# A change to a kernel

A Trainium2 kernel in raw Bass. Each change is traced through the code before it is run; then its result is given, and at the end why.

## The inputs

From the reference program:

~~~python
D_MODEL = 1024
BATCH = 1
SEQ = 256
DEPTH = 2
N_MIXERS = 2
N_POOL_LAYERS = (DEPTH + 1) // 2
N_ATTN_LAYERS = DEPTH // 2
POOL_WINDOWS = (2, 4, 8, 16)
POOL_GROUPS = len(POOL_WINDOWS)
POOL_CH = D_MODEL // POOL_GROUPS
ATTN_PATTERNS = ((128, 1), (512, 4), (2048, 16))
N_ATTN_GROUPS = len(ATTN_PATTERNS)
HEAD_DIM = 64
N_HEADS = D_MODEL // HEAD_DIM
Q_BLOCK = 128
N_EXPERTS = 64
TOP_K = 8
N_EXPERT_GROUPS = 8
TOPK_GROUPS = 4
D_EXPERT = 256
D_SHARED = 256
ROUTED_SCALE = 2.5
EXPERT_ROWS = 256
ALPHA = (2 * DEPTH) ** 0.25
BETA = (8 * DEPTH) ** -0.25
LN_EPS = 1e-5
kernel_name = "hybrid_pool_dilated_attn_moe_deepnorm"
F32 = jnp.float32
_drawn_inputs = setup_inputs
def setup_inputs(seed: int = 0) -> dict:
    key = jax.random.key(seed)
    ks = jax.random.split(key, 22)
    D = D_MODEL
    def nrm(k, shape, std):
        return jax.random.normal(k, shape, F32) * std
    return {
        "x": nrm(ks[0], (BATCH, SEQ, D), 1.0),
        "c": nrm(ks[1], (BATCH, D), 1.0),
        "ada_w": nrm(ks[2], (DEPTH, D, 6 * D), 0.2 * D ** -0.5),
        "ada_b": nrm(ks[3], (DEPTH, 6 * D), 0.02),
        "pool_w_in": nrm(ks[4], (N_POOL_LAYERS, D, D), D ** -0.5),
        "pool_w_grp": nrm(ks[5], (N_POOL_LAYERS, POOL_GROUPS, POOL_CH, POOL_CH), POOL_CH ** -0.5),
        "pool_scale": 1.0 + nrm(ks[6], (N_POOL_LAYERS, D), 0.1),
        "pool_w_out": nrm(ks[7], (N_POOL_LAYERS, D, D), BETA * D ** -0.5),
        "attn_w_in": nrm(ks[8], (N_ATTN_LAYERS, D, N_ATTN_GROUPS * 3 * D), D ** -0.5),
        "attn_w_out": nrm(ks[9], (N_ATTN_LAYERS, D, D), BETA * D ** -0.5),
        "ln1_g": 1.0 + nrm(ks[10], (DEPTH, D), 0.05),
        "ln1_b": nrm(ks[11], (DEPTH, D), 0.02),
        "router_w": nrm(ks[12], (DEPTH, D, N_EXPERTS), D ** -0.5),
        "router_b": nrm(ks[13], (DEPTH, N_EXPERTS), 0.01),
        "exp_w_gu": nrm(ks[14], (DEPTH, N_EXPERTS, D, 2 * D_EXPERT), D ** -0.5),
        "exp_w_down": nrm(ks[15], (DEPTH, N_EXPERTS, D_EXPERT, D), BETA * D_EXPERT ** -0.5),
        "sh_w_gu": nrm(ks[16], (DEPTH, D, 2 * D_SHARED), D ** -0.5),
        "sh_w_down": nrm(ks[17], (DEPTH, D_SHARED, D), BETA * D_SHARED ** -0.5),
        "ln2_g": 1.0 + nrm(ks[18], (DEPTH, D), 0.05),
        "ln2_b": nrm(ks[19], (DEPTH, D), 0.02),
    }
def setup_inputs(seed=0):
    import zlib
    import numpy as np
    out = dict(_drawn_inputs(seed))
    spreads = {}
    factors = {}
    for name, (base, spread) in spreads.items():
        noise = np.random.default_rng([zlib.crc32(name.encode()), seed]).standard_normal(out[name].shape)
        drawn = base * np.exp(spread * noise) if base else spread * noise
        out[name] = __import__('jax').numpy.asarray(drawn.astype(out[name].dtype))
    for name, factor in factors.items():
        out[name] = (out[name] * factor).astype(out[name].dtype)
    return out
~~~

## The kernel

This version passes the check below. Parts that the changes do not touch are left out, as marked.

~~~python
import math
from contextlib import ExitStack
import numpy as np
import concourse.bass as bass
from concourse import mybir
F32 = mybir.dt.float32
F32R = mybir.dt.float32r
BF16 = mybir.dt.bfloat16
I32 = mybir.dt.int32
ALU = mybir.AluOpType
ACT = mybir.ActivationFunctionType
AX = mybir.AxisListType
P = 128
D = 1024
KD = D // P
T = 256
TT = T // P
LAYERS = 2
MODS = 6
SH1, SC1, G2, G1, SH2, SC2 = range(MODS)
SOURCE = {SH1: 0, SC1: 1, G1: 2, SH2: 3, SC2: 4, G2: 5}
POOL_WINDOWS = (2, 4, 8, 16)
NG = 3
DILATIONS = (1, 4, 16)
STEPS = (128, 128, 128)
HD = 64
HEADS = 16
HB = 4
BATCHES = HEADS // HB
BCOL = HB * HD
E = 64
TOPK = 8
EG = 8
TOPG = 4
HID = 256
KH = HID // P
ROUTED_SCALE = 2.5
SLOTS = 64
QUAD = 4
NQ = E // QUAD
OCT = 2 * QUAD
NO = E // OCT
ALPHA = (2 * LAYERS) ** 0.25
EPS = 1e-5
HALF = 512
UNIT = 2048
UNITS = 12
OUTSIDE = 1e30
C_ID, C_TRI, C_SLOT, C_LOW = 0, 128, 256, 320
C_SEL, C_ONE, C_TOKEN_OF_ROW, C_TOKEN = 384, 385, 386, 388
C_WORDS = C_TOKEN + T
SLOT_COLS = 3 * 8 + 2
COL_COND, COL_POOL, COL_BIAS, COL_NORM = 0, 8, 16, 80
COL_WORDS = 128
ADA_SLICES = 2 * MODS * LAYERS
ON_PE = (10, 11, 12, 13, 14, 15)
QUARTERS = 4
QCOL = D // QUARTERS
ON_DVE = (4, 5, 6, 7, 8, 9, 16, 17, 18, 19, 20, 21, 22, 23)
# ... lines 60 to 78 left out
    for it in range(TT):
# ... lines 80 to 88 left out
def slope(g, h):
    n = NG * HEADS
    return float(np.float32(2.0) ** np.float32(-8.0 * (g * HEADS + h + 1) / n))
class Steps:
    def __init__(self, engine, sem):
        self.engine, self.sem, self.n = engine, sem, 0
    def __call__(self, instruction):
        instruction.then_inc(self.sem, 1)
        self.n += 1
        return instruction
    def settle(self):
        self.engine.wait_ge(self.sem, self.n)
def build(nc, a, out):
    ctx = ExitStack()
    with ctx:
        def sb(name, shape, dt=F32):
            return ctx.enter_context(nc.sbuf_tensor(name, shape, dt))
        def sem(name):
            return ctx.enter_context(nc.semaphore(name))
        arena = (nc.sbuf_base + 31) // 32 * 32
        W = sb("weights", [P, UNITS * UNIT])
        M = sb("phase_memory", [P, 12288])
# ... lines 111 to 155 left out
        PS = ctx.enter_context(nc.psum_tensor("psum", [P, 8, HALF], F32))
        ident = cst[:, C_ID:C_ID + P]
        trib, onesb = (cbf[:, n * P:(n + 1) * P] for n in range(2))
        BGU, BD, BG = 4, 5, 7
        def phase(name, byte, shape, dt=F32):
            return nc.alloc_sbuf_tensor_at(name, shape, dt, offset=arena + 4 * UNITS * UNIT + byte)
        def in_route(name, n, shape, dt=F32):
            return nc.alloc_sbuf_tensor_at(name, shape, dt, offset=at_route + 4 * TT * E * n)
# ... lines 164 to 169 left out
        def in_weights(name, unit, shape, dt=F32, byte=0):
            return nc.alloc_sbuf_tensor_at(name, shape, dt, offset=arena + 4 * UNIT * unit + byte)
# ... lines 172 to 182 left out
        HT = phase("hidden_T", 43008, [P, KH, P])
        PT = phase("slots_T", 44032, [P, T], F32R)
# ... lines 185 to 202 left out
        def units(u0, n):
            return W[:, u0 * UNIT:(u0 + n) * UNIT]
# ... lines 205 to 207 left out
        def ada_half(n):
            return n % 2 if ada_slice[n][1] in (G1, G2) else 1 - n % 4 // 2 if 6 <= n < 10 else n % 4 // 2
# ... lines 210 to 216 left out
        def loaded(n):
            return ada_in[ada_place[n]], 16 * ada_place[:n + 1].count(ada_place[n])
        def sum_bank(n):
            return 3 if n >= 17 else 2 if n == 16 else (6, 7, 4, 5)[n - 12] if n >= 12 else 6 + n % 2
        def bank_read(n):
            return n if n >= 16 else 0 if n < 2 else min(n - 1, 12)
        def sums(n):
            return acc[:, n % 2, :] if n >= 16 or n % 4 < 2 or n in (10, 11) else more_sums[:, n % 4 - 2, :]
        def sums_free(n):
            return max(16, n - 1) if n >= 16 else n - 1 if n in (10, 11) else max(4, n - 3)
        def stage_of(n):
            L, kind = ada_slice[n]
            return 2 * L + (kind in (SC2, SH2))
        def quarter_w(i, q):
            return units((0, 1, 4, 5)[q] + 2 * i, 1).rearrange("p (k n) -> p k n", k=KD)
        def shift_bank(q):
            return 6 if q else 5
        def quarter_sums(i, q):
            return acc[:, i, q % 2 * QCOL:(q % 2 + 1) * QCOL]
# ... lines 236 to 238 left out
        def gu_w(s, k):
            return units(6 * (s // 2) + 2 * (k // 4) + s % 2, 1)[:, k % 4 * HALF:(k % 4 + 1) * HALF]
        def dn_w(s):
            return units(6 * (s // 2) + 4 + s % 2, 1).rearrange("p (k n) -> p k n", k=KH)
        FIRST_ORDER = (0, 1, 2, 3, 4, 5, 7, 6)
        def gu_half(n, h):
            return units(6 * n + 2 * h, 2)
        def dn_pair(n):
            return units(6 * n + 4, 2)
        RAW = 4
        RAW_UNITS = (9, 8, None, 10)
        SLICES = 9 * BATCHES + 4
        def slice_w(n):
            if RAW_UNITS[n % RAW] is None:
                return raw_extra[:, :, :]
            return units(RAW_UNITS[n % RAW], 1).rearrange("p (k n) -> p k n", k=KD)
        def proj_banks(n):
            return slice(4 + 2 * (n % 2), 6 + 2 * (n % 2))
        def is_query(n):
            return n < 9 * BATCHES and n % 9 % 3 == 0
# ... lines 259 to 288 left out
        raw_in = [sem(f"slice_in{n}") for n in range(RAW)]
        w_hi, w_lo = sem("slice_high"), sem("slice_low")
        dist_in = sem("dist_in")
        proj_mm, proj_high, proj_copied = sem("proj_mm"), sem("proj_high"), sem("proj_copied")
# ... lines 293 to 319 left out
        def bc_t(v):
            return v[:, None, :].broadcast_to([P, TT, v.shape[-1]])
        FIRST = (BG, BD + 1, BD, BGU)
# ... lines 323 to 332 left out
        def scores_late(h):
            return h % HB == HB - 1 and h // HB < BATCHES - 2
        def out_of_head(h):
            return {HEADS - 5: (0, 1), HEADS - 4: (2, 3), HEADS - 3: (4, 5), HEADS - 2: (6,)}.get(h, ())
        def place(h):
            return h // HB, h % HB // 2, h % 2
        def gemv_of_head(h):
            return (18 + h // 2, h % 2) if h < 10 else (ADA_SLICES - 1, h % 2) if 12 <= h < 14 else None
        def sum_of_head(h):
            return 17 + h // 2 if h % 2 == 0 and 2 <= h <= 10 else ADA_SLICES - 1 if h == HEADS - 2 else None
        def mixer_bank(n, t):
            return ((4, 0), (0, 2), (6, 4), (0, 2))[n][t]
        def hT_bank(m, t):
            return (None, (2, 4), (0, 2), (2, 0))[m][t]
        def shared_bank(L, t):
            return 2 + t
        def hT_chunk(m, t, k):
            return PS[:, hT_bank(m, t) + k // 4, k % 4 * P:(k % 4 + 1) * P]
        def u_bank(half, t):
            return 2 + 2 * half + t
        def z_bank(g):
            return (1, 3, 0, 2)[g]
        def y1_bank(g):
            return (4, 5, 1, 3)[g]
        def tokens_in(v, ks, t):
            return v[:, ks].rearrange("p k (r i) -> p k r i", r=4)[:, :, :, t * 32:(t + 1) * 32]
        def o_in(v, h):
            hb, pair, it = place(h)
            return in_order(v, 2 * hb + pair)[:, 2 * it:2 * it + 2]
        def o_out():
            return PS[:, 2, 0:P].rearrange("p (r i) -> p r i", r=2)
        def tokens_out(t, ks):
            return tmp[:, t, ks.start * P:ks.stop * P].rearrange("p (k r i) -> p k r i", k=4, r=4)
        def in_order(v, k):
            return v[:, k].rearrange("p (i r) -> p r i", r=4)
        def gain(engine, ops, step, n, tiles=range(TT)):
            engine.wait_ge(lnp_in, 32 * (n + 1))
            if n < 3:
                engine.wait_ge(hT_mm, 4 * n + 8)
            if n in (0, 2):
                engine.wait_ge(hi_ready, TT * (n // 2 + 1))
                engine.wait_ge(lo_ready, TT * (n // 2 + 1))
            for t in tiles:
                engine.wait_ge(norm_ready, TT * n + t + 1)
                step(ops.tensor_tensor(x[:, t], x[:, t], lnp[:, 0], ALU.mult))
                step.settle()
                ops.tensor_tensor(x[:, t], x[:, t], lnp[:, 1], ALU.add).then_inc(x_ready[t], 1)
            for t in tiles:
                engine.wait_ge(x_ready[t], n + 1)
        def slice_lower(ops, n):
            ops.tensor_tensor(wr[n % 3][:, 1], slice_w(n), wr[n % 3][:, 0].bitcast(F32), ALU.subtract).then_inc(w_lo, 1)
        @block.sync
        def _(sp):
            def load_ada(n):
                L, s = ada_slice[n]
                sp.dma_start(ada_w(n)[:, :, :] if ada_place[n] in ("S", "X") else ada_w(n), a["ada_w"][L, SOURCE[s], ada_half(n)]).then_inc(loaded(n)[0], 16)
# ... lines 389 to 410 left out
            def shared(L):
                sp.dma_start(shared_gu, a["sh_w_gu"][L].rearrange("(p k) n -> p k n", k=KD)).then_inc(shw_in, 16)
                sp.dma_start(dn_w(3), a["sh_w_down"][L].rearrange("(p k) n -> p k n", k=KH)).then_inc(shw_in, 16)
# ... lines 414 to 417 left out
                def load_gu(n, h):
                    j = slice(h * 2 * UNIT, (h + 1) * 2 * UNIT)
                    sp.dma_start(gu_half(n, h), gu_all[:, n, j]).then_inc(lo.gu_in[n][h], 16)
                def load_dn(e):
                    j = slice(e % 2 * UNIT, (e % 2 + 1) * UNIT)
                    sp.dma_start(dn_pair(e // 2)[:, j], dn_all[:, e // 2, j]).then_inc(lo.dn_in[e // 2], 16)
                def load_first_pair():
                    for h in range(2):
                        load_gu(0, h)
                    sp.dma_start(dn_pair(0), dn_all[:, 0]).then_inc(lo.dn_in[0], 16)
# ... lines 428 to 459 left out
                nw = sp.value_load(waves[0:1, 0:1], min_val=1, max_val=T // SLOTS)
                with sp.If(nw > 1):
                    with sp.Fori(1, nw) as w:
                        with sp.Fori(0, NQ) as q:
                            load_quad(q * 2, w * (2 * NQ) + q * 2)
                return nw
            nw = experts(0)
            def load_slice(n):
                if n < 9 * BATCHES:
                    src = a["attn_w_in"][n % 9, n // 9]
                else:
                    src = a["attn_w_out"][n - 9 * BATCHES]
                sp.dma_start(slice_w(n), src.rearrange("p (k n) -> p k n", k=KD)).then_inc(raw_in[n % RAW], 16)
            GEMV_LOADS = (9, 13, 19, 24, 28, 33, 39)
            pairs = sp.snap(nw * (E // 2))
            before_last = sp.value_load(waves[0:1, 1:2], min_val=E // 2 - 1, max_val=T // SLOTS * (E // 2) - 1)
            halves_before = sp.value_load(waves[0:1, 2:3], min_val=E - 2, max_val=T // SLOTS * E - 2)
            halves = sp.snap(nw * E)
            sp.wait_ge(loops[0].gu_mm, before_last)
            load_ada(12)
            load_ada(13)
            sp.wait_ge(loops[0].dn_mm, halves_before)
            load_ada(14)
            sp.wait_ge(loops[0].gu_mm, pairs)
            load_slice(0)
            load_ada(15)
            load_slice(1)
            sp.wait_ge(loops[0].dn_mm, halves)
            load_slice(3)
            sp.wait_ge(y_read, 2 * TT + 1)
            load_slice(2)
            sp.dma_start(distT[:, :, :], a["dist"].rearrange("p (t n) -> p t n", t=TT)).then_inc(dist_in, 16)
            load_ada(16)
            for n in range(RAW, SLICES):
                if n in GEMV_LOADS:
                    m = 17 + GEMV_LOADS.index(n)
                    sp.wait_ge(ada_acc, m - 10)
                    load_ada(m)
                sp.wait_ge(w_lo, n - RAW + 1)
                load_slice(n)
            sp.wait_ge(w_lo, SLICES)
            sp.wait_ge(o_ready, HEADS)
            shared(1)
            sp.wait_ge(y_ready, 4 * TT)
            experts(1)
            for t in range(TT):
                sp.wait_ge(x_ready[t], 3)
            for i, name in enumerate(("ln2_g", "ln2_b")):
                sp.dma_start(lnp[:, i, :], a[name][1][None, :].broadcast_to([P, D])).then_inc(last_norm_in, 16)
            sp.wait_ge(x_done, 1)
            sp.dma_start(out[0, 0:P, :], x[:, 0, :]).then_inc(out_done, 16)
            for half in range(2):
                c = slice(half * HALF, (half + 1) * HALF)
                sp.wait_ge(x_done, half + 2)
                sp.dma_start(out[0, P:, c], x[:, 1, c]).then_inc(out_done, 16)
            sp.wait_ge(out_done, 48)
        @block.gpsimd
        def _(pool):
            step = Steps(pool, pool_steps)
            G = nc.gpsimd
            def load_norm(n):
                L, s = n // 2, n % 2
                for i, name in enumerate((f"ln{s + 1}_g", f"ln{s + 1}_b")):
                    pool.dma_start(lnp[:, i, :], a[name][L][None, :].broadcast_to([P, D])).then_inc(lnp_in, 16)
            def load_router(L):
                pool.dma_start(rw[:, :, :], a["router_w"][L].rearrange("(p k) e -> p k e", k=KD)).then_inc(rw_in, 16)
            def load_router_bias(L):
                pool.dma_start(rb[:, :], a["router_b"][L][None, :].broadcast_to([P, E])).then_inc(rb_in, 16)
            def load_gate(L, i):
                row = (2, 5)[i]
                pool.dma_start(gate[:, i, :], a["ada_b"][L][None, row * D:(row + 1) * D].broadcast_to([P, D])).then_inc(gate_in[i], 16)
            pool.wait_ge(scale_mm, 4)
            load_gate(0, 0)
            pool.wait_ge(wout_in[1], 16)
            load_router(0)
            load_router_bias(0)
            load_gate(0, 1)
            load_norm(0)
            def shared_hidden(L):
                for t in range(TT):
                    pool.wait_ge(sh_silu, TT * L + t + 1)
                    G.tensor_tensor(hsh[:, t], hsh[:, t], sgs[:, t], ALU.mult).then_inc(sh_h, 1)
            def first_values(L):
                lo = loops[L]
                if L == 0:
                    pool.wait_ge(ada_mm, 1)
                    pool.wait_ge(norm_ready, TT)
                else:
                    pool.wait_ge(norm_ready, TT * 2 + TT)
                G.memset(yw[:, :, :].bitcast(F32), 0.0).then_inc(lo.yl, 1)
                G.memset(PT[:, :].bitcast(F32), 0.0).then_inc(lo.PT, 1)
            first_values(0)
            shared_hidden(0)
            pool.wait_ge(loops[0].h, 3)
            gain(pool, G, step, 0)
            pool.wait_ge(y_read, 4 * TT)
            load_gate(1, 0)
            pool.wait_ge(proj_copied, 1)
            load_norm(1)
            load_gate(1, 1)
            pool.wait_ge(sel_used, 1)
            load_router_bias(1)
            gain(pool, G, step, 1)
            load_norm(2)
            pool.wait_ge(o_ready, HEADS)
            load_router(1)
            first_values(1)
            shared_hidden(1)
            pool.wait_ge(loops[1].h, 3)
            gain(pool, G, step, 2)
        @block.scalar
        def _(act):
            copy = nc.scalar.copy
            act.wait_ge(cols_in, 16)
            nc.scalar.activation(csil[:, :], cols[:, COL_COND:COL_COND + KD], ACT.Silu).then_inc(cond_ready, 1)
            def ada_copy(n):
                act.wait_ge(ada_mm, ON_PE.index(n) + 1)
                if sums_free(n):
                    act.wait_ge(sum_mm, sums_free(n))
                copy(sums(n), PS[:, sum_bank(n), :]).then_inc(ada_copied, 1)
            def modulated(m, t, half, mms):
                act.wait_ge(hT_mm, mms)
                for k in range(4 * half, 4 * half + 4):
                    last = nc.scalar.activation(hT[:, k, t * P:(t + 1) * P], hT_chunk(m, t, k), ACT.Identity,
                                                bias=shiftc[:, m, k:k + 1], scale=scale[:, m, k:k + 1])
                last.then_inc(hT_act, 1)
            for q in range(QUARTERS):
                act.wait_ge(scale_mm, q + 1)
                if q >= 2:
                    act.wait_ge(sum_mm, q - 1)
                copy(quarter_sums(0, q), PS[:, 6, 0:QCOL]).then_inc(quarter_copied, 1)
                if q < 2:
                    act.wait_ge(shift_mm, q + 1)
                    copy(quarter_sums(1, q), PS[:, shift_bank(q), QCOL:2 * QCOL]).then_inc(quarter_copied, 1)
                act.wait_ge(sum_read, q + 1)
                act.wait_ge(hT_mm, q + 1)
                for k in (2 * q, 2 * q + 1):
                    last = nc.scalar.activation(hT[:, k, 0:P], PS[:, 0, k % 2 * P:(k % 2 + 1) * P], ACT.Identity,
                                                bias=shiftc[:, 0, k:k + 1], scale=scale[:, 0, k:k + 1])
                last.then_inc((hq_act, hT_act)[q % 2], 1)
            for half in range(2):
                for t in range(TT):
                    act.wait_ge(u_mm, 2 * half + t + 1)
                    copy(u[:, t, half * HALF:(half + 1) * HALF], PS[:, u_bank(half, t), :]).then_inc(u_act, 1)
            for g in range(4):
                act.wait_ge(z_mm, g + 1)
                copy(zT[:, 2 * g:2 * g + 2, :], PS[:, z_bank(g), :].rearrange("p (k t) -> p k t", k=2)).then_inc(z_act, 1)
            for k in range(KD):
                act.wait_ge(y1_mm, k // 2 + 1)
                nc.scalar.activation(y1T[:, k, :], PS[:, y1_bank(k // 2), (k % 2) * T:(k % 2 + 1) * T], ACT.Copy,
                                     scale=cols[:, COL_POOL + k:COL_POOL + k + 1]).then_inc(y1_act, 1)
            def load_sqrt():
                nc.scalar.activation(unused[:, :], cst[:, C_ONE:C_ONE + 1], ACT.Sqrt)
            def norm(n, tiles=range(TT)):
                for t in tiles:
                    deviation_root(n, t)
                    normalised(n, t)
            def deviation_root(n, t):
                act.wait_ge(var_ready, TT * n + t + 1)
                nc.scalar.activation(rstd[:, t:t + 1], mv[:, t, 1:2], ACT.Sqrt).then_inc(dev_ready, 1)
            def normalised(n, t):
                act.wait_ge(stat_ready, TT * n + t + 1)
                nc.scalar.activation(x[:, t, :], tmp[:, t, :], ACT.Identity, bias=shift[:, t:t + 1],
                                     scale=rstd[:, t:t + 1]).then_inc(norm_ready, 1)
            def moe(L):
                lo = loops[L]
                m = 2 * L + 1
                def slots_act(b, k, bank):
                    return nc.scalar.activation(XgT[b][:, k, :], PS[:, bank, :], ACT.Identity,
                                                bias=shiftc[:, m, k:k + 1], scale=scale[:, m, k:k + 1])
                def high(t):
                    copy(hfs[:, 0, t], x[:, t].rearrange("p (q k) -> p k q", k=KD)).then_inc(hi_ready, 1)
                def shared_parts(t):
                    act.wait_ge(sh_gu, TT * L + t + 1)
                    copy(hsh[:, t], PS[:, shared_bank(L, t), HID:2 * HID])
                    nc.scalar.activation(sgs[:, t], PS[:, shared_bank(L, t), 0:HID], ACT.Silu).then_inc(sh_silu, 1)
                def shared_T(t):
                    act.wait_ge(sh_T, TT * L + t + 1)
                    copy(HTs[:, :, t * P:(t + 1) * P], PS[:, 2, :].rearrange("p (k t) -> p k t", k=KH)[:, :, t * P:(t + 1) * P]).then_inc(sh_HT, 1)
                def sigmoid():
                    act.wait_ge(logits_mm, L + 1)
                    nc.scalar.activation(score[:, :, :], PS[:, BGU, T:T + TT * E].rearrange("p (t e) -> p t e", t=TT), ACT.Sigmoid).then_inc(sig_ready, 1)
                load_sqrt()
                if L == 0:
                    norm(0, (0,))
                    act.wait_ge(sum_read, 8)
                    modulated(m, 0, 0, 4 * m + 1)
                    norm(0, (1,))
                    act.wait_ge(norm_ready, 2)
                    high(0)
                    modulated(m, 1, 0, 4 * m + 3)
# ... lines 651 to 689 left out
                def first_octet(w):
                    for k in (1, 3, 5, 7):
                        act.wait_ge(lo.fill, w * (KD * NO) + FIRST_ORDER.index(k) + 1)
                        slots_act(0, k, FIRST[k % 4]).then_inc(lo.copy_act, 1)
# ... lines 694 to 703 left out
            def slice_high(n):
                if n < SLICES:
                    act.wait_ge(raw_in[n % RAW], 16 * (n // RAW + 1))
                    if n >= 3:
                        act.wait_ge(proj_mm, n - 2)
                    copy(wr[n % 3][:, 0], slice_w(n)).then_inc(w_hi, 1)
            load_sqrt()
            ada_copy(12)
# ... lines 712 to 740 left out
            def mixed_high(b):
                act.wait_ge(o_ready, HB * (b + 1))
                copy(hThi[:, 2 * b:2 * b + 2], mixedT[:, 2 * b:2 * b + 2]).then_inc(hT_act, 1)
# ... lines 744 to 778 left out
        def _(dve):
            step = Steps(dve, dve_steps)
            V = nc.vector
# ... lines 782 to 804 left out
            def ada_final(n):
                dve.wait_ge(sum_mm, n + 1)
                L, kind = ada_slice[n]
                half = ada_half(n)
                if kind in (G1, G2):
                    i = 0 if kind == G1 else 1
                    dve.wait_ge(gate_in[i], 16 * (L + 1))
                    g = gate[:, i, half * HALF:(half + 1) * HALF]
                    V.scalar_tensor_tensor(g, PS[:, sum_bank(n), :], 1.0, g, ALU.add, ALU.add).then_inc(sum_read, 1)
                    return
                m = stage_of(n)
                ks = slice(4 * half, 4 * half + 4)
                at = COL_BIAS + (2 * m + (kind in (SH1, SH2))) * KD + 4 * half
                bias = cols[:, at:at + 4]
                total = PS[:, sum_bank(n), 0:4]
                at = COL_NORM + 2 * (m - 1) * KD + 4 * half
                if kind in (SC1, SC2):
                    step(V.scalar_tensor_tensor(modc[:, :], total, 1.0, bias, ALU.add, ALU.add))
                    step.settle()
                    step(V.tensor_tensor(scale[:, m, ks], modc[:, :], cols[:, at:at + 4], ALU.mult))
                    V.tensor_tensor(shiftc[:, m, ks], modc[:, :], cols[:, at + KD:at + KD + 4], ALU.mult).then_inc(sum_read, 1)
                else:
                    dve.wait_ge(sum_read, n)
                    step(V.tensor_tensor(shiftc[:, m, ks], shiftc[:, m, ks], bias, ALU.add))
                    step.settle()
                    V.tensor_tensor(shiftc[:, m, ks], total, shiftc[:, m, ks], ALU.add).then_inc(sum_read, 1)
# ... lines 831 to 890 left out
            def centre(t):
                V.scalar_tensor_tensor(tmp[:, t], tmp[:, t], mv[:, t, 0:1], lnp[:, 0], ALU.subtract, ALU.mult).then_inc(centred, 1)
            def inverse(t):
                dve.wait_ge(dev_ready, TT * 3 + t + 1)
                step(V.reciprocal(rstd[:, t:t + 1], rstd[:, t:t + 1]))
            def finish(t, c):
                dve.wait_ge(centred, t + 1)
                step.settle()
                V.scalar_tensor_tensor(x[:, t, c], tmp[:, t, c], rstd[:, t:t + 1], lnp[:, 1, c], ALU.mult, ALU.add).then_inc(x_done, 1)
# ... lines 900 to 1000 left out
                        step(V.tensor_tensor(sel[:, :, :], sel[:, :, :], w3x[:, :, :, i], ALU.subtract))
                        step.settle()
                dve.wait_ge(rank_mm, L + 1)
                step(V.scalar_tensor_tensor(rank[:, :, :], PS[:, BGU, 0:TT * E].rearrange("p (t e) -> p t e", t=TT), 1.0,
                                            mask[:, :, :], ALU.add, ALU.mult))
                step(V.tensor_reduce(most[:, :], PS[:, BGU, TT * E:(TT + 1) * E], AX.X, ALU.max))
                step.settle()
                step(V.tensor_scalar(more[:, :], most[:, :], float(SLOTS), 1.0, ALU.is_gt, ALU.add))
                step.settle()
                step(V.scalar_tensor_tensor(more[:, :], most[:, :], 2.0 * SLOTS, more[:, :], ALU.is_gt, ALU.add))
                step.settle()
                step(V.scalar_tensor_tensor(more[:, :], most[:, :], 3.0 * SLOTS, more[:, :], ALU.is_gt, ALU.add))
                step.settle()
                V.tensor_scalar(waves[:, 1:2], more[:, :], float(E // 2), -1.0, ALU.mult, ALU.add)
                V.tensor_scalar(waves[:, 2:3], more[:, :], float(E), -2.0, ALU.mult, ALU.add)
                copy(waves[:, 0:1], more[:, :]).then_inc(waves_ready, 1)
                dve.wait_ge(waves_ready, L + 1)
            def slot_matrix(lo, b, first):
                r = rank[:, :, bass.ds(first, OCT)] if not isinstance(first, int) else rank[:, :, first:first + OCT]
                V.tensor_tensor(Pm[b][:, :, :].rearrange("p t (e s) -> p t e s", e=OCT), r[:, :, :, None].broadcast_to([P, TT, OCT, SLOTS]),
                                cst[:, C_SLOT:C_SLOT + SLOTS][:, None, None, :].broadcast_to([P, TT, OCT, SLOTS]), ALU.is_equal).then_inc(lo.P, 1)
            def slot_matrix_bf16(lo, b, first, filled):
                w = w3x[:, :, bass.ds(first, OCT), :] if not isinstance(first, int) else w3x[:, :, first:first + OCT, :]
                copy(wtok[:, b, :, 0:3 * OCT].rearrange("p t (e i) -> p t e i", i=3), w)
                dve.wait_ge(lo.P, filled)
                copy(Pmb[b][:, :, :], Pm[b][:, :, :].bitcast(F32)).then_inc(lo.Pb, 1)
            def moe(L):
                lo = loops[L]
                m = 2 * L + 1
                def slots_dve(b, k, bank):
                    return V.tensor_scalar(XgT[b][:, k, :], PS[:, bank, :], scale[:, m, k:k + 1], shiftc[:, m, k:k + 1], ALU.mult, ALU.add)
                def lower_h(t):
                    dve.wait_ge(hi_ready, TT * L + t + 1)
                    V.tensor_tensor(hfs[:, 1, t], x[:, t].rearrange("p (q k) -> p k q", k=KD), hfs[:, 0, t].bitcast(F32), ALU.subtract).then_inc(lo_ready, 1)
                dve.wait_ge(sum_read, (10, 24)[L])
                modulated(m, 0, 1, 4 * m + 2)
                lower_h(0)
                modulated(m, 1, 1, 4 * m + 4)
                lower_h(1)
                dve.wait_ge(logits_T_mm, L + 1)
                copy(lgT[:, :], PS[:, BGU, 0:T]).then_inc(logits_T, 1)
                route(L)
                if L == 0:
                    ada_final(10)
                    ada_final(11)
                dve.wait_ge(sh_gu, TT * (L + 1))
                V.memset(negmax[:, :], 0.0).then_inc(lo.h, 1)
                def pair(it, i, last_octet, next_matrix):
                    n = it * 8 + i
                    dve.wait_ge(lo.silu, n + 1)
                    V.tensor_tensor(hx[:, :], sg[:, :], PS[:, BGU, HID:2 * HID], ALU.mult).then_inc(lo.h, 1)
                    dve.wait_ge(lo.tr, n + 1)
                    for j in range(2):
                        s = slice(j * SLOTS, (j + 1) * SLOTS)
                        c = 3 * (2 * (i % 4) + j)
                        V.tensor_reduce(wslot[s, :], slot_cols[s, c:c + 3], AX.X, ALU.add)
                    last = V.tensor_tensor(PT[:, :], cst[:, C_TOKEN:C_TOKEN + T], slot_cols[:, 3 * OCT:3 * OCT + 1].broadcast_to([P, T]), ALU.is_equal)
                    last.then_inc(lo.PT, 1)
                    if not last_octet:
                        dve.wait_ge(lo.fill, n * 2 + 9)
                        slots_dve(1 - i // 4, 2 * (i % 4), BG).then_inc(lo.copy_dve, 1)
                    dve.wait_ge(lo.PT, n + 2)
                    for half in range(2):
                        dve.wait_ge(lo.yh, n * 2 + (half + 1))
                        c = slice(half * HALF, (half + 1) * HALF)
                        V.scalar_tensor_tensor(yw[:, 1, c], PS[:, BD + half, :], wslot[:, 0:1], yw[:, 0, c].bitcast(F32),
                                               ALU.mult, ALU.subtract).then_inc(lo.yl, 1)
                    if i % 4 == 3 and next_matrix is not None:
                        slot_matrix(lo, i // 4, next_matrix(i // 4))
                        slot_matrix_bf16(lo, i // 4, next_matrix(i // 4), it * 2 + (i // 4 + 3))
                nw = dve.value_load(waves[0:1, 0:1], min_val=1, max_val=T // SLOTS)
                with dve.Fori(0, nw) as w:
                    V.tensor_scalar(rank[:, :, :], rank[:, :, :], -float(SLOTS), None, ALU.add).then_inc(lo.rank, 1)
                    dve.wait_ge(lo.rank, w + 1)
                    slot_matrix(lo, 0, 0)
                    for k in (0, 2, 4, 6):
                        dve.wait_ge(lo.fill, w * (KD * NO) + FIRST_ORDER.index(k) + 1)
                        slots_dve(0, k, FIRST[k % 4]).then_inc(lo.copy_dve, 1)
                    slot_matrix(lo, 1, OCT)
                    for b in range(2):
                        slot_matrix_bf16(lo, b, b * OCT, w * NO + (b + 1))
                    with dve.Fori(0, NO // 2 - 1) as g:
                        for i in range(8):
                            pair(w * (NO // 2) + g, i, False, lambda b: dve.snap(g * (2 * OCT) + (b + 2) * OCT))
                    for i in range(8):
                        pair(w * (NO // 2) + (NO // 2 - 1), i, i >= 4, None)
                    dve.wait_ge(lo.Pb, w * NO + NO)
                return nw
            norm(0)
            nw = moe(0)
            norm(1, nw)
            def slice_low(n):
                if n < SLICES:
                    dve.wait_ge(w_hi, n + 1)
                    slice_lower(V, n)
            slice_low(0)
            for n in range(12, 16):
                ada_final(n)
            dve.wait_ge(sum_read, 16)
            for t in range(TT):
                dve.wait_ge(hT_mm, 8 + 2 * t + 2)
                for k in range(4, 8):
                    last = V.tensor_scalar(tmp[:, t, k * P:(k + 1) * P], hT_chunk(2, t, k), scale[:, 2, k:k + 1], shiftc[:, 2, k:k + 1],
                                           ALU.mult, ALU.add)
                last.then_inc(h_ready, 1)
                for half in range(2):
                    ks = slice(4 * half, 4 * half + 4)
                    dve.wait_ge(hT_act, 5 + 2 * t + half)
                    V.tensor_tensor(tokens_in(hTlo, ks, t), tokens_out(t, ks), tokens_in(hThi, ks, t).bitcast(F32), ALU.subtract).then_inc(hT_dve, 1)
            def projected(n):
                hb, j = n // 9, n % 9
                dve.wait_ge(proj_high, n + 1)
                at = qkv[:, hb % 2, j // 3, j % 3].rearrange("p (c t) -> p c t", c=2)
                V.scalar_tensor_tensor(at, PS[:, proj_banks(n), T:2 * T], HD ** -0.5 if is_query(n) else 1.0, at,
                                       ALU.mult, ALU.add).then_inc(proj_copied, 1)
            slice_low(1)
            slice_low(2)
            for n in range(9):
                projected(n)
                if n in (1, 2):
                    gemv(16, n - 1)
                if n == 5:
                    ada_final(16)
                if n in (5, 6):
                    gemv(17, n - 5)
                slice_low(n + 3)
            ada_final(17)
            dve.wait_ge(dist_in, 16)
            def head_scores(h):
                hb, pair, it = place(h)
                dve.wait_ge(s_mm, h + 1)
                for j in range(2):
                    for g, (c0, c1) in enumerate(((0, 256), (256, 384), (384, 512))):
                        last = V.scalar_tensor_tensor(PS[:, j, c0:c1], distT[:, it, c0:c1], -slope(g, hb * HB + 2 * pair + j),
                                                      PS[:, j, c0:c1], ALU.mult, ALU.add)
                last.then_inc(s_biased, 1)
                dve.wait_ge(s_biased, h + 1)
                for j in range(2):
                    V.tensor_reduce(negmax[:, j:j + 1], PS[:, j, :], AX.X, ALU.max, negate=True).then_inc(max_ready, 1)
            def softmax_inverse(h):
                dve.wait_ge(p_exp, 2 * (h + 1))
                V.reciprocal(zinv[:, :], zsum[:, :]).then_inc(z_ready, 1)
            def mixed_low(b):
                dve.wait_ge(hT_act, 8 + b + 1)
                two = slice(2 * b, 2 * b + 2)
                V.tensor_tensor(hTlo[:, two], mixedT[:, two], hThi[:, two].bitcast(F32), ALU.subtract).then_inc(hT_dve, 1)
            head_scores(0)
            softmax_inverse(0)
            for h in range(HEADS):
                before, after = proj_of_head(h)
                early = h < HEADS - 1 and not scores_late(h)
                for n in before:
                    projected(n)
                if early:
                    head_scores(h + 1)
                dve.wait_ge(t_mm, h + 1)
                copy(pT[:, 1], PS[:, 3, :]).then_inc(pT_dve, 1)
                if early:
                    softmax_inverse(h + 1)
                for n in before:
                    slice_low(n + 3)
                if h >= HEADS - HB and gemv_of_head(h) is not None:
                    gemv(*gemv_of_head(h))
                for n in after:
                    projected(n)
                if (n := sum_of_head(h)) is not None:
                    ada_final(n)
                dve.wait_ge(o_mm, h + 1)
                if h < HEADS - HB:
                    copy(o_in(mixedT, h), o_out()).then_inc(o_ready, 1)
                else:
                    dve.wait_ge(hT_act, h)
                    V.tensor_tensor(o_in(hTlo, h), o_out(), o_in(hThi, h).bitcast(F32), ALU.subtract).then_inc(o_ready, 1)
                if scores_late(h):
                    head_scores(h + 1)
                    softmax_inverse(h + 1)
                if h == HEADS - HB - 2:
                    for b in range(BATCHES - 2):
                        mixed_low(b)
                if h == HEADS - HB - 1:
                    mixed_low(BATCHES - 2)
                if h == HEADS - HB:
                    slice_low(SLICES - 1)
                for n in after:
                    slice_low(n + 3)
                if gemv_of_head(h) is not None and h < HEADS - HB:
                    gemv(*gemv_of_head(h))
            norm(2)
            nw = moe(1)
            last_norm(nw)
        @block.tensor
        def _(pe):
            mm = nc.tensor.matmul
            def ada(n):
                pe.wait_ge(*loaded(n))
                if bank_read(n):
                    pe.wait_ge(sum_read, bank_read(n))
                for k in range(KD):
                    cg = 32 * (k % 4)
                    last = mm(PS[cg:cg + 32, sum_bank(n), :], crep[:, k, :], ada_w(n)[:, k, :], start=k < 4, stop=k >= 4, tile_position=(0, cg))
                last.then_inc(ada_mm, 1)
            def ada_sum(n):
                on_pe = n in ON_PE
                if on_pe:
                    pe.wait_ge(ada_copied, ON_PE.index(n) + 1)
                else:
                    pe.wait_ge(ada_acc, ON_DVE.index(n) + 1)
                if bank_read(n):
                    pe.wait_ge(sum_read, bank_read(n))
                one = cst[:, C_SEL:C_SEL + 1] if on_pe else cst[:, C_ONE:C_ONE + 1]
                if ada_slice[n][1] in (G1, G2):
                    mm(PS[:, sum_bank(n), :], one.broadcast_to([P, P]), sums(n), start=True, stop=True).then_inc(sum_mm, 1)
                    return
                for k in range(4):
                    last = mm(PS[:, sum_bank(n), k:k + 1], sums(n)[:, k * P:(k + 1) * P], one, start=True, stop=True)
                last.then_inc(sum_mm, 1)
            def transpose_h(m, t):
                if m:
                    pe.wait_ge(norm_ready, TT * (m - 1) + t + 1)
                for k in range(KD):
                    chunk = hT_chunk(m, t, k)
                    if m == 2:
                        chunk = chunk.rearrange("p (r i) -> p i r", r=4)
                    last = nc.tensor.transpose(chunk, x[:, t, k::KD], ident)
                    if k % 4 == 3:
                        last.then_inc(hT_mm, 1)
# ... lines 1227 to 1251 left out
            def keep_clock(count, bank):
                for _ in range(count):
                    mm(PS[:, bank, :], onesb, onesb[:, 0:1].broadcast_to([P, HALF]), start=True, stop=True)
# ... lines 1255 to 1284 left out
            for g in range(4):
# ... lines 1286 to 1291 left out
                last.then_inc(z_mm, 1)
            ada_sum(4)
            for g in range(4):
                pe.wait_ge(z_act, g + 1)
# ... lines 1296 to 1299 left out
                last.then_inc(y1_mm, 1)
            ada_sum(5)
            for t in range(TT):
                for half in range(2):
# ... lines 1304 to 1312 left out
                for n in (6 + 2 * t, 7 + 2 * t):
                    ada_sum(n)
            def moe(L):
                lo = loops[L]
# ... lines 1317 to 1375 left out
                if L == 0:
                    ada(11)
                    ada_sum(10)
                    ada_sum(11)
                shared_down(1, 0)
                def gather(b, k, bank):
# ... lines 1382 to 1389 left out
                            for s in range(2):
                                last = mm(PS[:, 2 * t + half, :], PT[:, t * P:(t + 1) * P], yw[:, s, half * HALF:(half + 1) * HALF],
                                          start=False, stop=True, skip_group_check=True)
                            if done is not None:
                                last.then_inc(done, 1)
                def gate_up(it, i, last_octet):
                    n = it * 8 + i
                    ob, pair, ws = i // 4, i % 4, 2 * (i % 2)
                    copied = n + 8 - i if last_octet else n + 4
                    def products(ks):
                        for k in ks:
                            for j in range(2):
                                s0 = (2 * pair + j) * SLOTS
                                last = mm(PS[j * SLOTS:(j + 1) * SLOTS, BGU, :], XgT[ob][:, k, s0:s0 + SLOTS], gu_w(ws + j, k),
                                          start=k == 0, stop=k == KD - 1, tile_position=(0, j * SLOTS))
                        return last
                    if pair == 0:
                        pe.wait_ge(lo.copy_dve, copied - 1)
                        pe.wait_ge(lo.copy_act, copied)
                    else:
                        pe.wait_ge(lo.copy_act, copied)
                    pe.wait_ge(lo.gu_in[i % 2][0], it * 64 + 16 * (i // 2 + 1))
                    pe.wait_ge(lo.h, n + 1)
                    products(range(4)).then_inc(lo.gu_half, 1)
                    pe.wait_ge(lo.gu_in[i % 2][1], it * 64 + 16 * (i // 2 + 1))
                    products(range(4, 6))
                    if pair == 0:
                        pe.wait_ge(lo.copy_dve, copied)
                    products(range(6, KD)).then_inc(lo.gu_mm, 1)
                def scatter_pair(it, i, done=None):
                    n = it * 8 + i
                    pe.wait_ge(lo.yl, n * 2 + 3)
                    pe.wait_ge(lo.PT, n + 2)
                    scatter(done)
                def down(it, i, last_octet):
                    n = it * 8 + i
                    ob, pair, ws = i // 4, i % 4, 2 * (i % 2)
                    slots = slice(pair * 2 * SLOTS, (pair + 1) * 2 * SLOTS)
                    copied = n + 8 - i if last_octet else n + 4
                    if not last_octet:
                        if pair == 0:
                            pe.wait_ge(lo.P, it * 2 + (ob + 2))
                        pe.wait_ge(lo.copy_dve, copied)
                        gather(1 - ob, 2 * pair, BG)
                    pe.wait_ge(lo.h, n + 2)
                    for k in range(KH):
                        nc.tensor.transpose(PS[:, BD, k * P:(k + 1) * P], hx[:, k::KH], ident)
                    if pair == 0:
                        pe.wait_ge(lo.Pb, it * 2 + (ob + 1))
                    for t in range(TT):
                        last = mm(slot_cols, Pmb[ob][:, t, slots], wtok[:, ob, t, :], start=t == 0, stop=t == TT - 1)
                    last.then_inc(lo.tr, 1)
                    if not last_octet:
                        gather(1 - ob, 2 * pair + 1, BGU)
                    pe.wait_ge(lo.dn_in[i % 2], it * 64 + 16 * (i // 2 + 1 + i % 2))
                    pe.wait_ge(lo.HT, n + 1)
                    pe.wait_ge(lo.PT, n + 2)
                    for half in range(2):
                        for k in range(KH):
                            for j in range(2):
                                last = mm(PS[j * SLOTS:(j + 1) * SLOTS, BD + half, :], HT[:, k, j * SLOTS:(j + 1) * SLOTS],
                                          dn_w(ws + j)[:, k, half * HALF:(half + 1) * HALF],
                                          start=k == 0, stop=k == KH - 1, tile_position=(0, j * SLOTS))
                        last.then_inc(lo.dn_mm, 1)
                def first_octet(w):
                    pe.wait_ge(lo.P, w * NO + 1)
                    pe.wait_ge(lo.yl, w * E + 1)
                    pe.wait_ge(lo.h, w * (E // 2) + 1)
                    for k in FIRST_ORDER:
                        if k >= 4:
                            pe.wait_ge((lo.copy_dve, lo.copy_act)[k % 2], w * (E // 2) + (k - 2) // 2)
                        gather(0, k, FIRST[k % 4])
                shared_down(1, 1)
                pe.wait_ge(lo_ready, TT * (L + 1))
                pe.wait_ge(sum_read, (12, 24)[L])
                pe.wait_ge(waves_ready, L + 1)
                nw = pe.value_load(waves[0:1, 0:1], min_val=1, max_val=T // SLOTS)
                with pe.Fori(0, nw) as w:
                    first_octet(w)
                    gate_up(w * (NO // 2), 0, False)
                    with pe.Fori(0, NO // 2 - 1) as g:
                        for i in range(8):
                            it = w * (NO // 2) + g
                            down(it, i, False)
                            gate_up(it + (i + 1) // 8, (i + 1) % 8, False)
                            scatter_pair(it, i)
                    for i in range(8):
                        it = w * (NO // 2) + (NO // 2 - 1)
                        down(it, i, i >= 4)
                        if i < 7:
                            gate_up(it, i + 1, i >= 3)
                        scatter_pair(it, i, lo.accumulated if i == 7 else None)
            moe(0)
            for n in range(12, 16):
                ada(n)
            ada_sum(12)
            ada_sum(13)
            transpose_h(2, 0)
            ada_sum(14)
            ada_sum(15)
            transpose_h(2, 1)
            pe.wait_ge(sum_read, 16)
            keep_clock(20, 6)
            def three(out, parts, first, last):
                mm(out, *parts(0, 0), start=first, stop=False)
                mm(out, *parts(1, 0), start=False, stop=False)
                return mm(out, *parts(0, 1), start=False, stop=last)
            def project(n):
                j = n % 9
                if n >= 2:
                    pe.wait_ge(proj_copied, n - 1)
                if n == 0:
                    pe.wait_ge(sum_read, 16)
                    pe.wait_ge(hT_act, 7)
                    pe.wait_ge(hT_dve, 7)
                pe.wait_ge(w_lo, n + 1)
                w = wr[n % 3]
                for c in range(2):
                    for k in range(KD):
                        if n == 0 and c == 0 and k == 4:
                            pe.wait_ge(hT_act, 8)
                            pe.wait_ge(hT_dve, 8)
                        cols = slice(c * P, (c + 1) * P)
                        both = PS[:, proj_banks(n).start + c, :]
                        if j % 3 < 2:
                            mm(both, w[:, 0, k, cols], hparts[:, :, k, :], start=k == 0, stop=False)
                            last = mm(both[:, 0:T], w[:, 1, k, cols], hThi[:, k, :], start=False, stop=k == KD - 1)
                        else:
                            mm(both, hThi[:, k, cols], w[:, :, k, :], start=k == 0, stop=False)
                            last = mm(both[:, 0:T], hTlo[:, k, cols], w[:, 0, k, :], start=False, stop=k == KD - 1)
                last.then_inc(proj_mm, 1)
            def out_project(c):
                q, k = c // 2, c % 2
                n = 9 * BATCHES + q
                pe.wait_ge(w_lo, n + 1)
                if c < 6:
                    pe.wait_ge(hT_act, 8 + q + 1)
                    pe.wait_ge(hT_dve, 8 + q + 1)
                else:
                    pe.wait_ge(o_ready, HEADS - HB + 2 * (c - 5))
                w = wr[n % 3][:, :, :, :].rearrange("p w k n -> p w (k n)").rearrange("p w (k n) -> p w k n", k=2)
                for t in range(TT):
                    for half in range(2):
                        def parts(ph, pw):
                            return (hThi, hTlo)[ph][:, c, t * P:(t + 1) * P], w[:, pw, k, half * HALF:(half + 1) * HALF]
                        last = three(PS[:, mixer_bank(2, t) + half, :], parts, c == 0, c == KD - 1)
                        if c == KD - 1:
                            last.then_inc(y_ready, 1)
                if k == 1 and c < KD - 1:
                    last.then_inc(proj_mm, 1)
            for n in range(9):
                project(n)
                if n in (4, 8):
                    ada_sum(16 + n // 8)
            def scores(h):
                hb, pair, it = place(h)
                if h % HB == 0:
                    pe.wait_ge(proj_copied, 9 * (hb + 1))
                if h:
                    pe.wait_ge(p_exp, 2 * h)
                own = slice(pair * T + it * P, pair * T + (it + 1) * P)
                for g in range(NG):
                    keys = slice(pair * T, (pair + 1) * T) if g == 0 else own
                    c0 = 0 if g == 0 else T + (g - 1) * P
                    for j in range(2):
                        r = slice(j * HD, (j + 1) * HD)
                        last = mm(PS[:, j, c0:c0 + keys.stop - keys.start], qkv[r, hb % 2, g, 0, own], qkv[r, hb % 2, g, 1, keys],
                                  start=True, stop=True, tile_position=(j * HD, 0))
                last.then_inc(s_mm, 1)
            scores(0)
            for h in range(HEADS):
                hb, pair, it = place(h)
                before, after = proj_of_head(h)
                for n in before:
                    project(n)
                if h < HEADS - 1 and not scores_late(h):
                    scores(h + 1)
                if h == 0:
                    pe.wait_ge(sum_read, 18)
                if h:
                    pe.wait_ge(pT_act, h)
                    pe.wait_ge(pT_dve, h)
                    pe.wait_ge(o_ready, h)
                    if sum_of_head(h - 1) is not None:
                        pe.wait_ge(sum_read, sum_of_head(h - 1) + 1)
                for j in range(2):
                    pe.wait_ge(p_ready, 2 * h + j + 1)
                    for c in range(4):
                        last = nc.tensor.transpose(PS[:, 2 + j, c * P:(c + 1) * P], sp_[:, j, c * P:(c + 1) * P], ident)
                last.then_inc(t_mm, 1)
                for n in after:
                    project(n)
                for c in out_of_head(h):
                    if c == 0:
                        pe.wait_ge(proj_copied, 9 * BATCHES)
# ... lines 1585 to 1587 left out
                if sum_of_head(h) is not None:
                    ada_sum(sum_of_head(h))
                for c in range(4):
                    for j in range(2):
# ... lines 1592 to 1601 left out
_INS = ["x", "c", "ada_w", "ada_b", "pool_w_in", "pool_w_grp", "pool_scale", "pool_w_out", "attn_w_in", "attn_w_out",
# ... lines 1603 to 1605 left out
    def p_k(w, width):
        n = w.shape[1] // width
        return w.reshape(P, KD, n, width).transpose(2, 0, 1, 3).reshape(n, P, KD * width)
    def k_p(w, width):
        n = w.shape[1] // width
        return w.reshape(KD, P, n, width).transpose(2, 1, 0, 3).reshape(n, P, KD * width)
# ... lines 1612 to 1617 left out
    def by_column(w):
        return w.reshape(P, KD)
# ... lines 1620 to 1643 left out
def kernel(**inputs):
# ... lines 1645 to 1650 left out
    for name, value in packed({**{n: np.asarray(inputs[n]) for n in _INS}, **constant_arrays()}).items():
        value = np.ascontiguousarray(value)
        arrays[f"in_{name}"] = value
        aps[name] = nc.dram_tensor(f"in_{name}", value.shape, mybir.dt.from_np(value.dtype), kind="ExternalInput").ap()
    out = nc.dram_tensor("out_x", (1, T, D), mybir.dt.float32, kind="ExternalOutput").ap()
# ... lines 1656 to 1659 left out
~~~

## The check

Each version is built for the chip and then run in the instruction-level simulator with its race detector on. The run must end, and the outputs must be finite and agree with the reference within bounds. A version can fail by a data race, a semaphore race, a deadlock, NaN or inf, wrong values, a read of memory that it has not written, or a refusal by the build. The simulator fills memory that was never written with NaN and refuses most reads of bytes that still belong to an earlier tile.

## Change 1, to the kernel above

~~~diff
--- before.py
+++ after.py
@@ -552,6 +552,8 @@
             shared_hidden(0)
             pool.wait_ge(loops[0].h, 3)
             gain(pool, G, step, 0)
+            pool.wait_ge(w_hi, 1)
+            slice_lower(G, 0)
             pool.wait_ge(y_read, 4 * TT)
             load_gate(1, 0)
             pool.wait_ge(proj_copied, 1)
@@ -1093,7 +1095,6 @@
                 if n < SLICES:
                     dve.wait_ge(w_hi, n + 1)
                     slice_lower(V, n)
-            slice_low(0)
             for n in range(12, 16):
                 ada_final(n)
             dve.wait_ge(sum_read, 16)
@@ -1103,6 +1104,7 @@
                     last = V.tensor_scalar(tmp[:, t, k * P:(k + 1) * P], hT_chunk(2, t, k), scale[:, 2, k:k + 1], shiftc[:, 2, k:k + 1],
                                            ALU.mult, ALU.add)
                 last.then_inc(h_ready, 1)
+            for t in range(TT):
                 for half in range(2):
                     ks = slice(4 * half, 4 * half + 4)
                     dve.wait_ge(hT_act, 5 + 2 * t + half)
@@ -1482,11 +1484,9 @@
             moe(0)
             for n in range(12, 16):
                 ada(n)
-            ada_sum(12)
-            ada_sum(13)
+            for n in range(12, 16):
+                ada_sum(n)
             transpose_h(2, 0)
-            ada_sum(14)
-            ada_sum(15)
             transpose_h(2, 1)
             pe.wait_ge(sum_read, 16)
             keep_clock(20, 6)
~~~

### Trace

1. Hunks in order.
 - Pool: after `gain(pool, G, step, 0)`, adds `pool.wait_ge(w_hi, 1)` and `slice_lower(G, 0)`. This reads `slice_w(0)` (unit 9) and `wr[0][:, 0]`, writes `wr[0][:, 1]`, and increments `w_lo`.
 - Vector: `slice_low(0)` before `ada_final(12..15)` goes, with its wait `w_hi >= 1`.
 - Vector: the `t` loop is split, so both tiles' `tmp` writes (`h_ready`) precede all four `hTlo` writes (`hT_dve`).
 - Tensor: `ada_sum(14)` and `ada_sum(15)` (banks 4, 5) move ahead of `transpose_h(2, 0)`.

2. Operands of the moved subtract. It takes fp32 SBUF tensors of 8 x 256 elements per partition, and no operand is in PSUM. The Trainium skill's GPSIMD reference bars PSUM and allows elementwise work, more slowly. Data arrive before the read: `slice_high(0)` waits `raw_in[0] >= 16` before its copy raises `w_hi` to 1, so Pool's wait covers both inputs.

3. Could Pool's wait hang? `load_slice(0)` needs `loops[0].gu_mm >= pairs`, and `slice_high(0)` skips the `proj_mm` wait as n < 3. Pool finishes `gain` 0, including its `x_ready` increments, before the wait. Nothing printed makes `w_hi` = 1 depend on Pool's later instructions. Where Scalar issues `slice_high(0)` is left out.

4. Split Vector loop. t=0 waits `hT_mm >= 10`, t=1 waits 12, then `hT_act` 5, 6, 7, 8. `transpose_h(2, 1)` waits only `norm_ready >= 4` in the printed lines. It writes banks 2 and 3 while tile 0 uses banks 0 and 1. `tmp[:, 0]` and `tmp[:, 1]` are distinct, so moving t=1's multiply earlier overwrites nothing that tile 0 still reads. `hT_dve` still gains four increments in the same order.

5. Moved sums. `ada_sum(14)` waits `ada_copied >= 5` and `sum_read >= 12`; n=15 waits `ada_copied >= 6` and `sum_read >= 12`. `ada_copy(14)` needs `sum_mm >= 11` and n=15 needs 12, which `ada_sum(12)` can have supplied. Banks 4 and 5 are apart from banks 0 to 3 of the transposes. Would Scalar wait on `hT_mm` from `transpose_h(2, 0)` before `ada_copy(14)`? That part of Scalar's order is left out, so no deadlock can be claimed.

6. Who increments `w_lo` now? `slice_lower` is its only printed incrementer. Pool supplies slice 0; Vector supplies slices 1 to 39 through `slice_low`. Before the change all of them came in order from one queue. Consumers count: `project(0)` waits `w_lo >= 1`, `project(1)` waits 2, and SP's `load_slice(4)` waits `w_lo >= 4 - 4 + 1 = 1`.

7. Is Vector's `slice_low(1)` ordered after Pool's subtract? Vector's printed waits before it are `sum_mm` 13 to 16 in `ada_final`, `sum_read >= 16`, `hT_mm` 10 and 12, `hT_act` 5 to 8, `w_hi >= 2`. `w_hi` comes from Scalar, `hT_mm` from Tensor.
 Pool's signals: `gain` 0 gives `x_ready`, before the subtract. After it come `load_gate(1, 0)` (gate semaphore), `load_norm(1)` behind `proj_copied >= 1`, and `gain` 1.

8. Could the gate load close this? `ada_final` waits `gate_in` only for G1 or G2. Slices 12 to 15 feed `scale[:, 2]` and `shiftc[:, 2]`, used right after them, so they are SC1/SH1 and take no gate wait. Vector's `ada_final(16)` comes at n == 5, after `slice_low(1)`. Could `y_read` close it? Pool waits for `y_read >= 8`; that orders Vector before Pool's later work, not Pool's subtract before Vector. No printed line orders them.

9. Follow the counts. With Pool late, `slice_low(1)` raises `w_lo` from 0 to 1. `project(0)` passes `w_lo >= 1` and reads `w[:, 1, k, cols]` of `wr[0]`, still unwritten for slice 0. SP also passes its 1 and issues `load_slice(4)` into `RAW_UNITS[0]` = unit 9 while Pool may still read it. With Pool early, the same wait is met by Pool's increment. Two unordered increments can meet one wait.
 `slice_low(2)` extends this to value 2: increments from slices 1 and 2 can satisfy `project(1)` without slice 0.

10. Likely timing: Pool becomes free around the end of layer 0 and probably finishes first, so values may come out right. That is timing only; the race detector judges ordering.

11. Weighing: the operands are legal and the split loop holds. The moved sums have one unseen order. The printed fault is `w_lo` having two producers with no edge between them; the data races on `wr[0][:, 1]` and unit 9 follow from that wait. Forecast: a semaphore race on `w_lo`.

Verdict before the run: it fails with a semaphore race (chance of passing: 6 in 100).

### Result

The version failed with a semaphore race.

~~~text
SemaphoreRace: DVE (I-2851) increments semaphore 193:slice_low from 1 to 2 and is not ordered after SP (I-304)'s wait for it >= 1, which can be met by Pool (I-595) (incremented it to 1) and also by this update: on hardware the wait may pass after either.
~~~

## Trying a fix

Steps 6 to 9 found it: SP's wait for `w_lo` >= 1 can be met by Pool (I-595) or by DVE (I-2851), Vector's `slice_low(1)`. Vector needs an edge from Pool's increment; one wait before `slice_low(1)` covers all later Vector increments and the other consumers.

~~~diff
--- before.py
+++ after.py
@@ -1116,4 +1116,5 @@
                 V.scalar_tensor_tensor(at, PS[:, proj_banks(n), T:2 * T], HD ** -0.5 if is_query(n) else 1.0, at,
                                        ALU.mult, ALU.add).then_inc(proj_copied, 1)
+            dve.wait_ge(w_lo, 1)
             slice_low(1)
             slice_low(2)
~~~

At Vector's new wait only Pool can have raised `w_lo`, so each later increment follows the one counted by waits for 1; data waits on `wr[0]` and unit 9 then hold too. Pool's subtract needs `w_hi` and `gain` 0, and no printed line makes either wait for `slice_low(1)`, so a deadlock is unlikely. No count changes. The remaining risk is a fault at a later point, perhaps in memory shared through left-out lines. Chance of passing: 90 in 100.

The patched version passed the check.

The run confirms that the wait clears the reported semaphore race and that no deadlock or later fault shows in the simulator; the patched version was not run on a chip. The patch cures the fault. It gives up only the chance for Vector's `slice_low(1)`, and what follows it in Vector's queue, to overlap Pool's subtract, and all hunks of the change stay. No run tested the moved sums or the split loop alone.

## Why change 1 failed

The message names a wait that the increment is not ordered after. The rule behind it: an increment that can also meet a wait must be ordered after that wait, or after the increment that the wait counted. Before the change, `slice_low(0)` ran on Vector ahead of `slice_low(1)`, so one in-order engine raised the count in slice order. The harm follows from the code: the order with Vector first was not run, but a chip allows it.

The trace in hindsight. Steps 6 to 9 decided it: the producers of `w_lo`, Vector's missing wait, and the SP wait for 1 that the message most likely names.

Step 5 is false in one place. It says of the counts 11 and 12 that "`ada_sum(12)` can have supplied" them. `ada_sum(12)` raises `sum_mm` to 13; `ada_sum(10)` and `ada_sum(11)` give 11 and 12. Step 7's list of Vector's waits leaves out, in `ada_final`, the `step.settle()` waits on `dve_steps` and the wait for `sum_read` >= n of the shift kinds. It also leaves out the waits inside `moe(0)`, some of which Pool meets, but with signals that it gives before its subtract. In the printed lines Vector raises `dve_steps` and `sum_read` itself, so the step's conclusion stands.

Step 8 inferred the kinds of slices 12 to 15 without the left-out `ada_slice`. Steps 3 and 5 left Scalar's unseen order open; the patched version keeps both placements and passes, so neither deadlocks in the simulator. The second faults of step 9, on `wr[0][:, 1]` and unit 9, did not show in the patched version's run. Step 10's timing guess agrees with the recorded order.

To carry over. When one producer of a counted semaphore moves to another engine, check that each remaining increment that could meet a wait meant for the moved one is ordered after the moved increment or after that wait, since each consumer's threshold stands for a particular item.
